# A change to a kernel

A Trainium2 kernel in Tile for eight cores. Each change is traced through the code before it is run; then its result is given, and at the end why.

## The inputs

From the reference program:

~~~python
D_MODEL = 1024
BATCH = 1
SEQ = 512
DEPTH = 2
CHUNK = 64
D_MIX = D_MODEL
CONV_CH = D_MIX // 4
CONV_WIDTH = 31
HEAD_DIM = 64
N_Q_HEADS = (D_MIX // 2) // HEAD_DIM
N_KV_HEADS = 2
Q_PER_KV = N_Q_HEADS // N_KV_HEADS
ATTN_WIDTH = N_Q_HEADS * HEAD_DIM
KV_WIDTH = N_KV_HEADS * HEAD_DIM
WINDOW = 128
WINDOW_CHUNKS = WINDOW // CHUNK
ROPE_THETA = 500000.0
ROPE_DIM = HEAD_DIM // 4
GMLP_WIDTH = D_MIX // 4
GMLP_HEADS = 4
GMLP_HEAD_DIM = GMLP_WIDTH // GMLP_HEADS
GMLP_BLOCK = 128
OFF_CONV = 0
OFF_Q = OFF_CONV + 2 * CONV_CH
OFF_K = OFF_Q + ATTN_WIDTH
OFF_V = OFF_K + KV_WIDTH
OFF_GMLP = OFF_V + KV_WIDTH
D_IN = OFF_GMLP + 2 * GMLP_WIDTH
N_EXPERTS = 16
N_GROUPS = 4
EXPERTS_PER_GROUP = N_EXPERTS // N_GROUPS
TOP_K = 2
D_EXPERT = D_MODEL // 2
LN_EPS = 1e-5
DN_ALPHA = (2 * DEPTH) ** 0.25
DN_BETA = (8 * DEPTH) ** -0.25
kernel_name = 'hybrid_conv_swa_gmlp_moe_block'
_drawn_inputs = setup_float32
def setup_float32(seed: int = 0) -> dict:
    key = jax.random.key(0)
    ks = jax.random.split(key, 24)
    f32 = jnp.float32
    def nrm(k, shape, scale):
        return jax.random.normal(k, shape, f32) * scale
    return {
        'x': nrm(ks[0], (BATCH, SEQ, D_MODEL), 1.0),
        'w_in': nrm(ks[1], (DEPTH, D_MODEL, D_IN), D_MODEL ** -0.5),
        'b_in': nrm(ks[2], (DEPTH, D_IN), 0.02),
        'conv_w': nrm(ks[3], (DEPTH, CONV_WIDTH, CONV_CH), CONV_WIDTH ** -0.5),
        'conv_b': nrm(ks[4], (DEPTH, CONV_CH), 0.02),
        'conv_ln_g': 1.0 + nrm(ks[5], (DEPTH, CONV_CH), 0.02),
        'conv_ln_b': nrm(ks[6], (DEPTH, CONV_CH), 0.02),
        'attn_sinks': nrm(ks[7], (DEPTH, N_Q_HEADS), 0.5),
        'gmlp_ln_g': 1.0 + nrm(ks[8], (DEPTH, GMLP_WIDTH), 0.02),
        'gmlp_ln_b': nrm(ks[9], (DEPTH, GMLP_WIDTH), 0.02),
        'gmlp_w_s': nrm(ks[10], (DEPTH, GMLP_HEADS, GMLP_BLOCK, GMLP_BLOCK), GMLP_BLOCK ** -0.5),
        'gmlp_b_s': 1.0 + nrm(ks[11], (DEPTH, GMLP_HEADS, GMLP_BLOCK), 0.02),
        'w_out': nrm(ks[12], (DEPTH, D_MIX, D_MODEL), (D_MIX ** -0.5) * DN_BETA),
        'b_out': nrm(ks[13], (DEPTH, D_MODEL), 0.02),
        'ln_mix_g': 1.0 + nrm(ks[14], (DEPTH, D_MODEL), 0.02),
        'ln_mix_b': nrm(ks[15], (DEPTH, D_MODEL), 0.02),
        'w_router': nrm(ks[16], (D_MODEL, N_EXPERTS), D_MODEL ** -0.5),
        'router_bias': nrm(ks[17], (N_EXPERTS,), 0.01),
        'exp_w_gate': nrm(ks[18], (DEPTH, N_EXPERTS, D_MODEL, D_EXPERT), D_MODEL ** -0.5),
        'exp_w_up': nrm(ks[19], (DEPTH, N_EXPERTS, D_MODEL, D_EXPERT), D_MODEL ** -0.5),
        'exp_w_down': nrm(ks[20], (DEPTH, N_EXPERTS, D_EXPERT, D_MODEL), (D_EXPERT ** -0.5) * DN_BETA),
        'ln_ffn_g': 1.0 + nrm(ks[21], (DEPTH, D_MODEL), 0.02),
        'ln_ffn_b': nrm(ks[22], (DEPTH, D_MODEL), 0.02),
    }
def setup_float32(seed=0):
    import zlib
    import numpy as np
    out = dict(_drawn_inputs(seed))
    spreads = {}
    factors = {'conv_b': 3.059,
     'conv_ln_g': 4.06,
     'conv_ln_b': 5.261,
     'attn_sinks': 29.626,
     'gmlp_ln_g': 5.831,
     'gmlp_ln_b': 7.469,
     'gmlp_b_s': 5.387}
    for name, (base, spread) in spreads.items():
        noise = np.random.default_rng([zlib.crc32(name.encode()), seed]).standard_normal(out[name].shape)
        drawn = base * np.exp(spread * noise) if base else spread * noise
        out[name] = __import__('jax').numpy.asarray(drawn.astype(out[name].dtype))
    for name, factor in factors.items():
        out[name] = (out[name] * factor).astype(out[name].dtype)
    return out
def setup_inputs():
    return {k: jnp.asarray(v).astype(jnp.bfloat16) for k, v in setup_float32(0).items()}
~~~

## The kernel

This version passes the check below.

~~~python
import numpy as np
import ml_dtypes
from concourse import mybir
import concourse.bass as bass
BF = mybir.dt.bfloat16
F32 = mybir.dt.float32
FH = mybir.dt.float16
ACT = mybir.ActivationFunctionType
ALU = mybir.AluOpType
AX = mybir.AxisListType
RG = [list(range(8))]
ALPHA = 4.0 ** 0.25
EPS = 1e-5
ES = ("core_a", "core_b", "hbm")
def input_shard_spec():
    e = (None, ES, None, None)
    return {"exp_w_gate": e, "exp_w_up": e, "exp_w_down": e}
def _consts():
    p = np.arange(128)
    ident = np.eye(128, dtype=np.float32)
    swp = np.zeros((128, 128), np.float32)
    for m in range(128):
        d = m % 64
        if d < 8:
            swp[m + 8, m] = 1.0
        elif d < 16:
            swp[m - 8, m] = 1.0
    ustr = (p[:, None] < p[None, :]).astype(np.float32)
    iota = np.broadcast_to(np.arange(384)[None, :], (128, 384)).astype(np.float32)
    half = ((p[:, None] % 64 == p[None, :] % 64) / 1024.0).astype(np.float32)
    cb = np.concatenate([ident, swp, ustr, iota, half], axis=1).astype(np.float16)
    d = p % 64
    inv = np.power(np.float32(500000.0), -np.arange(8, dtype=np.float32) / np.float32(8.0))
    rope = np.zeros((8, 128, 770), np.float32)
    for c in range(8):
        own = 64 * c + np.arange(64)
        pos = np.concatenate([own, own, own, own, own - 64, own]).astype(np.float32)
        ang = pos[None, :] * inv[np.minimum(d, 15) % 8][:, None]
        rot = (d < 16)[:, None]
        rope[c, :, 0:384] = np.where(rot, np.cos(ang), 1.0)
        sgn = np.where(d < 8, -1.0, 1.0)[:, None]
        rope[c, :, 384:768] = np.where(rot, sgn * np.sin(ang), 0.0)
        rope[c, :, 768] = 1.0 if c > 0 else 0.0
        rope[c, :, 769] = float(c % 2)
    return cb, rope.astype(np.float16)
def kernel(tc, ins, outs):
    nc = tc.nc
    V, S, G, T, SP = nc.vector, nc.scalar, nc.gpsimd, nc.tensor, nc.sync
    pid = nc.partition_id()
    par = pid % 2
    prv = (pid + 7) % 8
    cb_np, rope_np = _consts()
    cb_d = nc.inline_tensor(cb_np, name="cb_tab")
    rope_d = nc.inline_tensor(rope_np, name="rope_tab")
    x_d = ins["x"][0]
    out_d = outs[0][0]
    from contextlib import ExitStack
    with ExitStack() as st:
        cp = st.enter_context(tc.sbuf_pool(name="cp", bufs=1))
        wp = st.enter_context(tc.sbuf_pool(name="wp", bufs=1))
        ap_ = st.enter_context(tc.sbuf_pool(name="act", bufs=1))
        sm = st.enter_context(tc.sbuf_pool(name="sm", bufs=2))
        pp = st.enter_context(tc.psum_pool(name="pp", bufs=8))
        def ps(shape, dt=F32, name="ps"):
            return pp.tile(shape, dt, tag="ps", name=name)
        def mm(out, lhsT, rhs, start, stop, skip=False):
            return T.matmul(out, lhsT=lhsT, rhs=rhs, start=start, stop=stop, skip_group_check=skip)
        xown = ap_.tile([128, 512], BF, name="xown0")
        xprv = ap_.tile([128, 512], BF, name="xprv0")
        for h in range(2):
            SP.dma_start(out=xown[h * 64:h * 64 + 64, :], in_=x_d[bass.ds(pid * 64, 64), h * 512:h * 512 + 512])
            S.dma_start(out=xprv[h * 64:h * 64 + 64, :], in_=x_d[bass.ds(prv * 64, 64), h * 512:h * 512 + 512])
        cb = cp.tile([128, 896], FH, name="cb")
        SP.dma_start(out=cb[:], in_=cb_d[:, :])
        cw = cp.tile([31, 2, 256], BF, name="cw")
        S.dma_start(out=cw[:], in_=ins["conv_w"].rearrange("l k c -> k l c"))
        rows_bin = cp.tile([1, 2, 1792], BF, name="rows_bin")
        S.dma_start(out=rows_bin[:], in_=ins["b_in"][None, :, :])
        prm = cp.tile([12, 128], BF, name="prm")
        for i, nm in enumerate(("conv_ln_g", "conv_ln_b", "gmlp_ln_g")):
            S.dma_start(out=prm[i * 4:i * 4 + 4, :], in_=ins[nm].rearrange("l (c p) -> (l c) p", p=128))
        ident, swp, ustr = (cb[:, i * 128:i * 128 + 128] for i in range(3))
        iota = cb[:, 384:768]
        rope = cp.tile([128, 770], FH, name="rope")
        sink = cp.tile([128, 2, 4], BF, name="sink")
        rows_cb = cp.tile([1, 2, 256], BF, name="rows_cb")
        wsraw = ap_.tile([64, 8, 128], BF, name="wsraw", tag="big2")
        rows_bs = cp.tile([1, 8, 64], BF, name="rows_bs")
        glb = cp.tile([128, 2, 256], BF, name="glb")
        rows_bo = cp.tile([1, 2, 1024], BF, name="rows_bo")
        wr = cp.tile([128, 8, 16], BF, name="wr")
        rbias = cp.tile([64, 16], BF, name="rbias")
        small = [
            (rope[:], rope_d[bass.ds(pid, 1)].rearrange("o p a -> (o p) a")),
            (rows_cb[:], ins["conv_b"][None, :, :]),
            (sink[0:64], ins["attn_sinks"][None, :, 0:4].broadcast_to([64, 2, 4])),
            (sink[64:128], ins["attn_sinks"][None, :, 4:8].broadcast_to([64, 2, 4])),
            (wsraw[:], ins["gmlp_w_s"][:, :, bass.ds(par * 64, 64), :].rearrange("l h i j -> i (l h) j")),
            (rows_bs[:], ins["gmlp_b_s"][:, :, bass.ds(par * 64, 64)].rearrange("l h i -> (l h) i")[None, :, :]),
            (glb[:], ins["gmlp_ln_b"][None, :, :].broadcast_to([128, 2, 256])),
            (rows_bo[:], ins["b_out"][None, :, :]),
        ]
        LNP = {}
        def load_ln(l):
            lnp = cp.tile([128, 4, 512], BF, name=f"lnp{l}")
            for i, nm in enumerate(("ln_mix_g", "ln_mix_b", "ln_ffn_g", "ln_ffn_b")):
                for h in range(2):
                    SP.dma_start(out=lnp[h * 64:h * 64 + 64, i, :], in_=ins[nm][l:l + 1, h * 512:h * 512 + 512].broadcast_to([64, 512]))
            LNP[l] = lnp
        def load_win(l, extra=(), gate=None):
            win = wp.tile([128, 8, 1792], BF, tag="win", name=f"win{l}")
            if gate is not None:
                G.tensor_copy(win[0:1, :, 0:1], gate.broadcast_to([1, 8, 1]))
            extra = list(extra)
            for k in range(8):
                SP.dma_start(out=win[:, k], in_=ins["w_in"][l, k * 128:k * 128 + 128, :])
                if extra:
                    o, i = extra.pop(0)
                    SP.dma_start(out=o, in_=i)
            for o, i in extra:
                SP.dma_start(out=o, in_=i)
            return win
        def load_wo(l, gate=None):
            wo = wp.tile([128, 8, 1024], BF, tag="wo", name=f"wo{l}")
            if gate is not None:
                G.tensor_copy(wo[0:1, :, 0:1], gate.broadcast_to([1, 8, 1]))
            SP.dma_start(out=wo[:, 0:2], in_=ins["w_out"][l, 0:256].rearrange("(k p) f -> p k f", p=128))
            SP.dma_start(out=wo[:, 6:8], in_=ins["w_out"][l, 768:1024].rearrange("(k p) f -> p k f", p=128))
            for j in range(2):
                SP.dma_start(out=wo[j * 64:j * 64 + 64, 2:6], in_=ins["w_out"][l, 256 + j * 256:512 + j * 256].rearrange("(i p) f -> p i f", p=64))
            return wo
        EXPN = {"wg": ("exp_w_gate", 8, 512), "wu": ("exp_w_up", 8, 512), "wd": ("exp_w_down", 4, 1024)}
        def load_exp(l, which, gate=None):
            nm, kk, ff = EXPN[which]
            w = wp.tile([128, 2, kk, ff], BF, name=f"{nm}{l}", tag=nm)
            if gate is not None:
                G.tensor_copy(w[0:1, :, 0:kk:kk // 2, 0:1], gate.broadcast_to([1, 2, 2, 1]))
            for e in range(2):
                src = ins[nm][l, e].rearrange("(k p) f -> p k f", p=128)
                for q in range(2):
                    SP.dma_start(out=w[:, e, q * kk // 2:(q + 1) * kk // 2], in_=src[:, q * kk // 2:(q + 1) * kk // 2])
            return w
        win0 = load_win(0, small)
        W = {0: (win0, load_wo(0))}
        load_ln(0)
        SP.dma_start(out=wr[:], in_=ins["w_router"].rearrange("(k p) e -> p k e", p=128))
        SP.dma_start(out=rbias[:], in_=ins["router_bias"][None, :].broadcast_to([64, 16]))
        X = {0: {"wg": load_exp(0, "wg"), "wu": load_exp(0, "wu")}}
        identb = cp.tile([128, 128], BF, name="identb")
        V.tensor_copy(identb[:], ident)
        half = cp.tile([128, 128], F32, name="half")
        V.tensor_copy(half[:], cb[:, 768:896])
        onesr = cp.tile([1, 512], BF, name="onesr")
        V.memset(onesr[:], 1.0)
        onesh = cp.tile([128, 128], FH, name="onesh")
        V.memset(onesh[:], 1.0)
        RG8 = cp.tile([64, 8], F32, name="RG8")
        V.memset(RG8[:], -1e30)
        onesf = cp.tile([128, 1], F32, name="onesf")
        V.memset(onesf[:], 1.0 / 256.0)
        mhalf = cp.tile([128, 1], F32, name="mhalf")
        V.memset(mhalf[:], -0.5)
        epsr = cp.tile([1, 2], F32, name="epsr")
        V.memset(epsr[:, 0:1], 0.0)
        V.memset(epsr[:, 1:2], EPS)
        onesr32 = cp.tile([1, 128], F32, name="onesr32")
        V.memset(onesr32[:], 1.0)
        identf = cp.tile([64, 64], F32, name="identf")
        V.tensor_copy(identf[:], ident[0:64, 0:64])
        nsink = cp.tile([128, 2, 4], F32, name="nsink")
        V.tensor_scalar_mul(nsink[:], sink[:], -1.0)
        qbd = cp.tile([128, 4, 2, 64], FH, name="qbd")
        V.memset(qbd[:], 0.0)
        pt = ps([128, 12], BF, "prmT")
        T.transpose(pt[:], prm[:], identb[0:12, 0:12])
        prc = cp.tile([128, 12], F32, name="prc")
        V.tensor_scalar_mul(prc[:], pt[:], 0.5)
        pw = ps([128, 2, 2, 32], BF, "cwT")
        for l in range(2):
            for c in range(2):
                T.transpose(pw[:, l, c, 0:31], cw[:, l, c * 128:c * 128 + 128], identb[0:31, 0:31])
        cwT = cp.tile([128, 2, 2, 32], F32, name="cwT")
        V.tensor_scalar_mul(cwT[:, :, :, 0:31], pw[:, :, :, 0:31], 0.5)
        DIAG = {}
        def build_diag(l, after=(None, None, None)):
            dg = wp.tile([128, 2, 31, 128], BF, name=f"diag{l}", tag="diag")
            DIAG[l] = dg
            vi, si, gi = after
            for eng, ins_, lst in ((V, vi, range(0, 31)), (S, si, range(31, 49)), (G, gi, range(49, 62))):
                def emit():
                    for n in lst:
                        c, k = n // 31, n % 31
                        w = cwT[:, l, c, k:k + 1]
                        if eng is S:
                            S.activation(dg[:, c, k, :], identb[:], ACT.Copy, scale=w)
                        else:
                            eng.tensor_scalar(dg[:, c, k, :], identb[:], w, 1.0, op0=ALU.mult, op1=ALU.mult)
                if ins_ is None:
                    emit()
                else:
                    with tc.issue_after(ins_.ins):
                        emit()
        flags = cp.tile([128, 2], F32, name="flags")
        V.tensor_copy(flags[:], rope[:, 768:770])
        maskr = cp.tile([1, 4, 128], BF, name="maskr")
        V.memset(maskr[:], 0.0)
        V.tensor_scalar(maskr[:, :, 0:64], onesr[:, 0:256].rearrange("o (a b) -> o a b", a=4), flags[0:1, 0:1], 1.0, op0=ALU.mult, op1=ALU.subtract)
        V.tensor_scalar_mul(maskr[:, :, 0:64], maskr[:, :, 0:64], 1e30)
        wsb = ap_.tile([64, 8, 128], BF, name="wsb", tag="big1")
        V.tensor_scalar_mul(wsb[:, :, 0:64], wsraw[:, :, 0:64], flags[0:64, 1:2])
        V.tensor_copy(wsb[:, :, 64:128], wsraw[:, :, bass.ds(par * 64, 64)])
        wT = cp.tile([128, 8, 64], BF, name="wT")
        gB = cp.tile([128, 2, 2, 64], F32, name="gB")
        def gmlp_setup(step):
            if step == 0:
                pws = ps([128, 8, 64], BF, "pws")
                for i in range(8):
                    T.transpose(pws[:, i, :], wsb[:, i, :], identb[0:64, 0:64])
                V.tensor_copy(wT[:], pws[:])
                return
            pgb = ps([128, 2, 2, 64], F32, "pgb")
            for l in range(2):
                for h in range(4):
                    o = pgb[(h % 2) * 64:(h % 2) * 64 + 64, l, h // 2, :]
                    mm(o, glb[:, l, h * 64:h * 64 + 64], wT[:, l * 4 + h, :], True, False, True)
                    mm(o, onesr[:, 0:64], rows_bs[:, l * 4 + h, :], False, True, True)
            V.tensor_scalar_mul(gB[:], pgb[:], 0.5)
        def transpose_x(xT, src, off, dt, idn):
            p = ps([128, 4, 2, 64], dt, "xTp")
            for k in range(4):
                T.transpose(p[:, k].rearrange("p a b -> p (a b)"), src[:, k * 128:k * 128 + 128], idn)
            V.tensor_copy(xT[:, 0:4, off:off + 64], p[:, :, 0, :])
            S.copy(xT[:, 4:8, off:off + 64], p[:, :, 1, :])
        def ln_tail(z, s2, n, l, gi, xo):
            pst = ps([128, 2], F32, "pst")
            mm(pst[:], onesr32[:], epsr[:], True, False)
            for c in range(n):
                mm(pst[:], half[:], s2[:, c, :], False, c == n - 1)
            nv = sm.tile([128, 1], F32, name="nv")
            ms = sm.tile([128, 1], F32, name="ms")
            V.tensor_copy(ms[:], pst[:, 0:1])
            V.scalar_tensor_tensor(nv[:], ms[:], ms[:], pst[:, 1:2], op0=ALU.mult, op1=ALU.subtract, reverse1=True)
            rs = sm.tile([128, 1], F32, name="rs")
            G.tensor_tensor(rs[:], nv[:], mhalf[:], op=ALU.pow)
            V.scalar_tensor_tensor(z[:], z[:], ms[:], LNP[l][:, gi, :], op0=ALU.subtract, op1=ALU.mult)
            V.scalar_tensor_tensor(xo[:], z[:], rs[:], LNP[l][:, gi + 1, :], op0=ALU.mult, op1=ALU.add)
        def bcast(pairs, key, pat, sizes=None):
            with tc.collective(replica_groups=RG, shared_outs=[o for o, _ in pairs], sems=len(pairs)) as cc:
                incs = []
                for (o, i), s in zip(pairs, cc.sems):
                    incs.append(cc.remote_dma_broadcast_einops(o, i, remote_sem=s, sizes=sizes, **{key: pat}))
                for (o, i), s, n in zip(pairs, cc.sems, incs):
                    cc.wait_inc(s, n, acquire=[o])
        def mixing(l, xown, get_prv):
            win, wo = W[l]
            diag = DIAG.get(l)
            rb = rows_bin[:, l, :]
            dt, idn = (BF, identb[:]) if l == 0 else (FH, ident)
            OWN, PRV, ALL, HAL = slice(64, 128), slice(0, 64), slice(0, 128), slice(32, 128)
            xT = ap_.tile([128, 8, 128], dt, name="xT", tag="xT")
            transpose_x(xT, xown, 64, dt, idn)
            if l == 0:
                transpose_x(xT, get_prv(), 0, dt, idn)
            qk = ps([128, 384], F32, "qk")
            ag = ps([128, 4, 128], F32, "ag")
            uv = ps([128, 384], F32, "uv")
            vps = ps([128, 128], F32, "vps")
            C, K = True, False
            qcol = lambda i, j: slice(512 + (j * 4 + i) * 64, 576 + (j * 4 + i) * 64)
            g_q = [(qk[j * 64:j * 64 + 64, i * 64:i * 64 + 64], qcol(i, j), OWN, C) for i in range(4) for j in range(2)]
            g_u = [(uv[:, c * 64:c * 64 + 64], slice(1280 + c * 128, 1408 + c * 128), OWN, C) for c in range(2)]
            g_k = [(qk[:, 256:384], slice(1024, 1152), ALL, C)]
            g_ag = [(ag[:, i, 0:96], slice(i * 128, i * 128 + 128), HAL, C) for i in range(4)]
            g_gv = [(uv[:, 128:384], slice(1536, 1792), ALL, K)]
            g_v = [(vps[:], slice(1152, 1280), ALL, K)]
            def run(items, k, first=False, last=False):
                for n, (o, cs, ts, ch) in enumerate(items):
                    a, b = (rb[:, cs], onesr[:, ts]) if k < 0 else (win[:, k, cs], xT[:, k, ts])
                    if not ch:
                        a, b = b, a
                    mm(o, a, b, first and n == 0, last, True)
            run(g_k + g_q, -1, True)
            run(g_ag, -1, True)
            run(g_gv + g_u, -1, True)
            run(g_v, -1, True)
            if l == 0:
                for k in range(8):
                    run(g_k + g_q + g_ag + g_gv + g_u + g_v, k, False, k == 7)
                    if k == 0:
                        build_diag(0)
                        diag = DIAG[0]
                    if k == 5:
                        gmlp_setup(0)
                    if k == 6:
                        gmlp_setup(1)
            else:
                for k in range(8):
                    run(g_q, k, False, k == 7)
                own = [
                    [(ag[:, i, 32:96], slice(i * 128, i * 128 + 128), OWN, C) for i in range(4)],
                    g_u + [(uv[64:128, 128:384], slice(1536, 1792), OWN, K)],
                    [(vps[64:128, :], slice(1152, 1280), OWN, K)],
                    [(qk[:, 320:384], slice(1024, 1152), OWN, C)],
                ]
                for it in own:
                    for k in range(8):
                        run(it, k, False, k == 7)
            qkq = ap_.tile([128, 256], FH, name="qkq", tag="qkq")
            S.copy(qkq[:], qk[:, 0:256])
            swq = ps([128, 256], F32, "swq")
            mm(swq[:], swp, qkq[:], True, True)
            t1 = ap_.tile([128, 256], FH, name="t1", tag="t1")
            V.tensor_tensor(t1[:], qkq[:], rope[:, 0:256], op=ALU.mult)
            t2 = ap_.tile([128, 256], FH, name="t2", tag="t2")
            V.tensor_tensor(t2[:], swq[:], rope[:, 384:640], op=ALU.mult)
            for j in range(2):
                sl = slice(j * 64, j * 64 + 64)
                V.tensor_tensor(qbd[sl, :, j, :], t1[sl].rearrange("p (i q) -> p i q", q=64), t2[sl].rearrange("p (i q) -> p i q", q=64), op=ALU.add)
            if l > 0:
                transpose_x(xT, get_prv(), 0, dt, idn)
                prv_ = [
                    [(qk[:, 256:320], slice(1024, 1152), PRV, C)],
                    [(ag[:, i, 0:32], slice(i * 128, i * 128 + 128), slice(32, 64), C) for i in range(4)],
                    [(uv[0:64, 128:384], slice(1536, 1792), PRV, K)],
                    [(vps[0:64, :], slice(1152, 1280), PRV, K)],
                ]
                for it in prv_:
                    for k in range(8):
                        run(it, k, False, k == 7)
            qkk = ap_.tile([128, 128], FH, name="qkk", tag="qkk")
            S.copy(qkk[:], qk[:, 256:384])
            swk = ps([128, 128], F32, "swk")
            mm(swk[:], swp, qkk[:], True, True)
            t1k = ap_.tile([128, 128], FH, name="t1k", tag="t1k")
            V.tensor_tensor(t1k[:], qkk[:], rope[:, 256:384], op=ALU.mult)
            t2k = ap_.tile([128, 128], FH, name="t2k", tag="t2k")
            V.tensor_tensor(t2k[:], swk[:], rope[:, 640:768], op=ALU.mult)
            kr = ap_.tile([128, 128], FH, name="kr", tag="kr")
            V.tensor_tensor(kr[:], t1k[:], t2k[:], op=ALU.add)
            th = ap_.tile([128, 2, 96], F32, name="th", tag="th")
            S.activation(th[:], ag[:, 2:4, 0:96], ACT.Tanh, scale=0.5)
            glu = ap_.tile([128, 2, 96], FH, name="glu", tag="glu")
            V.scalar_tensor_tensor(glu[:], th[:], 1.0, ag[:, 0:2, 0:96], op0=ALU.add, op1=ALU.mult)
            V.tensor_scalar_mul(glu[:, :, 0:32], glu[:, :, 0:32], flags[:, 0:1])
            vsb = ap_.tile([128, 128], FH, name="vsb", tag="vsb")
            S.copy(vsb[:], vps[:])
            sq = ap_.tile([128, 384], F32, name="sq", tag="sq")
            S.activation(sq[:], uv[:], ACT.Square, scale=0.044715 ** 0.5)
            V.scalar_tensor_tensor(sq[:], sq[:], 1.0, uv[:], op0=ALU.add, op1=ALU.mult)
            S.activation(sq[:], sq[:], ACT.Tanh, scale=0.7978845608028654)
            cat = ap_.tile([128, 8, 64], FH, name="cat", tag="cat")
            sc = ps([128, 4, 128], F32, "sc")
            mm(sc[:].rearrange("p a b -> p (a b)"), onesr[:, 0:128], maskr[:].rearrange("o a b -> o (a b)"), True, False, True)
            for i in range(4):
                mm(sc[:, i, :], qbd[:, i].rearrange("p a b -> p (a b)"), kr[:], False, True, True)
            cv = ps([128, 2, 64], F32, "cv")
            for c in range(2):
                mm(cv[:, c, :], rows_cb[:, l, c * 128:c * 128 + 128], onesr[:, 0:64], True, False, True)
                for k in range(31):
                    mm(cv[:, c, :], diag[:, c, k, :], glu[:, c, 2 + k:66 + k], False, k == 30, True)
            nmx = sm.tile([128, 4], F32, name="nmx")
            V.tensor_reduce(nmx[:], sc[:], axis=AX.X, op=ALU.max, negate=True)
            nm = sm.tile([128, 4], F32, name="nm")
            V.scalar_tensor_tensor(nm[:], nmx[:], 0.125, nsink[:, l, :], op0=ALU.mult, op1=ALU.min)
            uvs = ap_.tile([128, 384], F32, name="uvs", tag="uvs")
            V.scalar_tensor_tensor(uvs[:], sq[:], 1.0, uv[:], op0=ALU.add, op1=ALU.mult)
            g6 = sm.tile([128, 6], F32, name="g6")
            V.bn_stats(g6[:], uvs[:, 128:384])
            gmv = sm.tile([128, 2], F32, name="gmv")
            V.bn_aggr(gmv[:], g6[:])
            V.tensor_single_scalar(gmv[:, 1:2], gmv[:, 1:2], 4.0 * EPS, op=ALU.add)
            G.tensor_tensor(gmv[:, 1:2], gmv[:, 1:2], mhalf[:], op=ALU.pow)
            vh = ap_.tile([128, 256], FH, name="vh", tag="vh")
            V.tensor_scalar(vh[:], uvs[:, 128:384], gmv[:, 0:1], gmv[:, 1:2], op0=ALU.subtract, op1=ALU.mult)
            es = sm.tile([128, 4], F32, name="es")
            V.tensor_tensor(es[:], sink[:, l, :], nm[:], op=ALU.add)
            den = sm.tile([128, 4], F32, name="den")
            pr = ap_.tile([128, 4, 128], FH, name="pr", tag="pr")
            for i in range(4):
                S.activation(pr[:, i, :], sc[:, i, :], ACT.Exp, bias=nm[:, i:i + 1], scale=0.125, accum_out=den[:, i:i + 1])
            S.activation(es[:], es[:], ACT.Exp)
            cs = ap_.tile([128, 2, 2, 64], F32, name="cs", tag="cs")
            V.tensor_copy(cs[:, 0], cv[:])
            S.activation(cs[:, 1], cv[:], ACT.Square)
            cst = ps([64, 2], F32, "cst")
            mm(cst[:], onesr32[:, 0:64], epsr[:], True, False, True)
            for q in range(2):
                for c in range(2):
                    mm(cst[:, q:q + 1], cs[:, q, c, :], onesf[:, 0:1], False, c == 1, True)
            sv = ps([128, 2, 64], F32, "sv")
            for h in range(4):
                mm(sv[(h % 2) * 64:(h % 2) * 64 + 64, h // 2, :], vh[:, h * 64:h * 64 + 64], wT[:, l * 4 + h, :], True, True, True)
            gm = ap_.tile([128, 2, 64], F32, name="gm", tag="gm")
            for c in range(2):
                V.scalar_tensor_tensor(gm[:, c, :], sv[:, c, :], prc[:, 8 + l * 2 + c:9 + l * 2 + c], gB[:, l, c, :], op0=ALU.mult, op1=ALU.add)
            V.tensor_tensor(cat[:, 6:8, :], gm[:], uvs[:, 0:128].rearrange("p (c q) -> p c q", q=64), op=ALU.mult)
            V.tensor_tensor(den[:], den[:], es[:], op=ALU.add)
            V.reciprocal(den[:], den[:])
            for i in range(4):
                if i % 2 == 0:
                    V.tensor_scalar_mul(pr[:, i, :], pr[:, i, :], den[:, i:i + 1])
                else:
                    S.activation(pr[:, i, :], pr[:, i, :], ACT.Copy, scale=den[:, i:i + 1])
            cmr = sm.tile([64, 2], F32, name="cmr")
            V.tensor_copy(cmr[:, 0:1], cst[:, 0:1])
            cva = sm.tile([64, 1], F32, name="cva")
            V.scalar_tensor_tensor(cva[:], cmr[:, 0:1], cmr[:, 0:1], cst[:, 1:2], op0=ALU.mult, op1=ALU.subtract, reverse1=True)
            G.tensor_tensor(cmr[:, 1:2], cva[:], mhalf[0:64], op=ALU.pow)
            pT = ps([128, 4, 128], FH, "pT")
            for i in range(4):
                T.transpose(pT[:, i, :], pr[:, i, :], ident)
            pTs = ap_.tile([128, 4, 128], FH, name="pTs", tag="pTs")
            V.tensor_copy(pTs[:, 0:2], pT[:, 0:2])
            S.copy(pTs[:, 2:4], pT[:, 2:4])
            cbc = ps([128, 2, 64], F32, "cbc")
            for q in range(2):
                mm(cbc[:, q, :], cmr[:, q:q + 1].broadcast_to([64, 128]), identf[0:64, :], True, True, True)
            oT = ps([128, 4, 64], F32, "oT")
            for j in range(2):
                mm(oT[j * 64:j * 64 + 64], vsb[:, j * 64:j * 64 + 64], pTs[:, :, j * 64:j * 64 + 64], True, True, True)
            S.copy(cat[:, 2:6, :], oT[:])
            bc = lambda q: cbc[:, q:q + 1, :].broadcast_to([128, 2, 64])
            V.tensor_tensor(cs[:, 0], cs[:, 0], bc(0), op=ALU.subtract)
            V.tensor_tensor(cs[:, 0], cs[:, 0], bc(1), op=ALU.mult)
            for c in range(2):
                V.tensor_scalar(cs[:, 0, c, :], cs[:, 0, c, :], prc[:, l * 2 + c:l * 2 + c + 1], prc[:, 4 + l * 2 + c:5 + l * 2 + c], op0=ALU.mult, op1=ALU.add)
            S.activation(cs[:, 1], cs[:, 0], ACT.Tanh)
            V.scalar_tensor_tensor(cat[:, 0:2, :], cs[:, 1], 1.0, cs[:, 0], op0=ALU.add, op1=ALU.mult)
            mo = ps([128, 512], F32, "mo")
            for h in range(2):
                o = mo[h * 64:h * 64 + 64, :]
                mm(o, onesr[:, 0:64], rows_bo[:, l, h * 512:h * 512 + 512], True, False, True)
            ORD = (6, 7, 2, 3, 4, 5, 0, 1)
            for k in ORD:
                for h in range(2):
                    mm(mo[h * 64:h * 64 + 64, :], cat[:, k, :], wo[:, k, h * 512:h * 512 + 512], False, k == ORD[-1], True)
            z = ap_.tile([128, 512], F32, name="z", tag="z")
            s2 = sm.tile([128, 2, 2], F32, name="s2")
            zq = ap_.tile([128, 512], BF, tag="zq", name="zq")
            for c in range(2):
                sl = slice(c * 256, c * 256 + 256)
                V.scalar_tensor_tensor(z[:, sl], xown[:, sl], ALPHA, mo[:, sl], op0=ALU.mult, op1=ALU.add, accum_out=s2[:, c, 0:1])
                S.activation(zq[:, sl], z[:, sl], ACT.Square, accum_out=s2[:, c, 1:2])
            x1 = ap_.tile([128, 512], FH, name="x1", tag="x1")
            ln_tail(z, s2, 2, l, 0, x1)
            return x1
        def router(x1):
            xr = ap_.tile([128, 4, 128], FH, name="xr", tag="xr")
            p = ps([128, 4, 128], FH, "xrp")
            for k in range(4):
                T.transpose(p[:, k, :], x1[:, k * 128:k * 128 + 128], ident)
            S.copy(xr[:], p[:])
            lg = ps([64, 16], F32, "lg")
            for h in range(2):
                for k in range(4):
                    mm(lg[:], xr[:, k, h * 64:h * 64 + 64], wr[:, h * 4 + k, :], h + k == 0, h + k == 4)
            mx = sm.tile([64, 1], F32, name="rmx")
            V.tensor_reduce(mx[:], lg[:], axis=AX.X, op=ALU.max, negate=True)
            ex = sm.tile([64, 16], F32, name="rex")
            den = sm.tile([64, 1], F32, name="rden")
            S.activation(ex[:], lg[:], ACT.Exp, bias=mx[:], accum_out=den[:])
            V.reciprocal(den[:], den[:])
            sel = sm.tile([64, 4, 4], F32, name="sel")
            selv = sel[:].rearrange("p a b -> p (a b)")
            V.scalar_tensor_tensor(selv, ex[:], den[:], rbias[:], op0=ALU.mult, op1=ALU.add)
            pm = sm.tile([64, 2, 4, 2], F32, name="pm")
            V.tensor_tensor(pm[:, 0], sel[:, :, 0:4:2], sel[:, :, 1:4:2], op=ALU.max)
            V.tensor_tensor(pm[:, 1], sel[:, :, 0:4:2], sel[:, :, 1:4:2], op=ALU.add)
            t1 = sm.tile([64, 4], F32, name="rt1")
            V.tensor_tensor(t1[:], pm[:, 0, :, 0], pm[:, 0, :, 1], op=ALU.add)
            t2 = sm.tile([64, 4], F32, name="rt2")
            V.tensor_tensor(t2[:], pm[:, 1, :, 0], pm[:, 1, :, 1], op=ALU.max)
            gs8 = RG8
            V.tensor_tensor(gs8[:, 0:4], t1[:], t2[:], op=ALU.max)
            g8 = sm.tile([64, 8], F32, name="g8")
            V.max(g8[:], gs8[:])
            gi = sm.tile([64, 8], mybir.dt.uint32, name="gi")
            V.max_index(gi[:], g8[:], gs8[:])
            gif = sm.tile([64, 1], F32, name="gif")
            V.tensor_copy(gif[:], gi[:, 0:1])
            pen = sm.tile([64, 4], F32, name="pen")
            V.tensor_scalar(pen[:], iota[0:64, 0:4], gif[:], -1e30, op0=ALU.not_equal, op1=ALU.mult)
            mk = sm.tile([64, 4, 4], F32, name="mk")
            V.tensor_tensor(mk[:], sel[:], pen[:, :, None].broadcast_to([64, 4, 4]), op=ALU.add)
            mkv = mk[:].rearrange("p a b -> p (a b)")
            e8 = sm.tile([64, 8], F32, name="e8")
            V.max(e8[:], mkv)
            ei = sm.tile([64, 8], mybir.dt.uint32, name="ei")
            V.max_index(ei[:], e8[:], mkv)
            eif = sm.tile([64, 2], F32, name="eif")
            V.tensor_copy(eif[:], ei[:, 0:2])
            ma = sm.tile([64, 16], F32, name="ma")
            V.tensor_scalar(ma[:], iota[0:64, 0:16], eif[:, 0:1], None, op0=ALU.is_equal)
            V.scalar_tensor_tensor(ma[:], iota[0:64, 0:16], eif[:, 1:2], ma[:], op0=ALU.is_equal, op1=ALU.add)
            gt = sm.tile([64, 16], F32, name="gt")
            sg = sm.tile([64, 1], F32, name="sg")
            V.scalar_tensor_tensor(gt[:], ma[:], 1.0, ex[:], op0=ALU.mult, op1=ALU.mult, accum_out=sg[:])
            V.reciprocal(sg[:], sg[:])
            V.tensor_scalar_mul(gt[:], gt[:], sg[:])
            return gt
        def moe(l, x1):
            wg, wu = X[l]["wg"], X[l]["wu"]
            xall = ap_.tile([128, 4, 1024], FH, name="xall", tag="big1")
            bcast([(xall[:, :, h * 512:h * 512 + 512], x1[h * 64:h * 64 + 64, :]) for h in range(2)], "repeat", "R (j p) f -> S (R p) j f", dict(p=16))
            gt = router(x1)
            gall = ap_.tile([128, 4, 16], F32, name="gall", tag="gall")
            bcast([(gall[:], gt[:])], "repeat", "R (j p) f -> S (R p) j f", dict(p=16))
            if l == 0:
                X[0]["wd"] = load_exp(0, "wd", gall[0:1, 0, 15:16])
                g1 = gall[0:1, 0:1, 15:16]
                win1 = load_win(1, (), g1)
                W[1] = (win1, load_wo(1, g1))
                load_ln(1)
            wd = X[l]["wd"]
            gsel = sm.tile([128, 2, 4], F32, name="gsel")
            V.tensor_copy(gsel[:].rearrange("p e j -> p j e"), gall[:, :, bass.ds(pid * 2, 2)])
            mk = sm.tile([128, 2, 4], FH, name="mkb")
            V.tensor_single_scalar(mk[:, 0], gsel[:, 0], 0.0, op=ALU.is_gt)
            V.tensor_scalar(mk[:, 1], gsel[:, 1], 0.0, -1.0, op0=ALU.is_gt, op1=ALU.mult)
            pos = ps([128, 2, 4], F32, "pos")
            mm(pos[:], ustr, mk[:], True, False, True)
            for s in range(1, 4):
                mm(pos[:, :, s:4], onesh[:], mk[:, :, 0:4 - s], False, s == 3, True)
            ghl = sm.tile([128, 2, 4, 2], FH, name="ghl")
            G.tensor_copy(ghl[:, :, :, 0], gsel[:])
            gi = G.tensor_tensor(ghl[:, :, :, 1], gsel[:], ghl[:, :, :, 0], op=ALU.subtract)
            pm = sm.tile([128, 2, 4], F32, name="posm")
            V.tensor_scalar(pm[:, 0], mk[:, 0], -4096.0, 4096.0, op0=ALU.mult, op1=ALU.add)
            V.tensor_scalar(pm[:, 1], mk[:, 1], 4096.0, 4479.0, op0=ALU.mult, op1=ALU.add)
            V.tensor_tensor(pm[:], pm[:], pos[:], op=ALU.add)
            P = ap_.tile([128, 4, 384], FH, name="P", tag="P")
            for j in range(4):
                for e in range(2):
                    V.tensor_scalar(P[:, j, e * 192:e * 192 + 192], iota[:, e * 192:e * 192 + 192], pm[:, e, j:j + 1], None, op0=ALU.is_equal)
            xg = ap_.tile([128, 8, 384], FH, name="xg", tag="xg")
            for m in range(8):
                p = ps([128, 384], F32, "xgp")
                for j in range(4):
                    mm(p[:], xall[:, j, m * 128:m * 128 + 128], P[:, j, :], j == 0, j == 3)
                if m % 2 == 0:
                    si = S.copy(xg[:, m, :], p[:])
                else:
                    vi = V.tensor_copy(xg[:, m, :], p[:])
            PT = ap_.tile([128, 3, 4, 128], FH, name="PT", tag="PT")
            for t in range(3):
                ptp = ps([128, 4, 128], FH, "ptp")
                for j in range(4):
                    T.transpose(ptp[:, j, :], P[:, j, t * 128:t * 128 + 128], ident)
                if t == 1:
                    S.copy(PT[:, t], ptp[:])
                else:
                    V.tensor_copy(PT[:, t], ptp[:])
            gsp = ps([128, 3, 2], F32, "gsp")
            for (t, lo, hi, c0, e) in ((0, 0, 128, 0, 0), (1, 0, 64, 128, 0), (1, 64, 128, 192, 1), (2, 0, 128, 256, 1)):
                for j in range(4):
                    mm(gsp[lo:hi, t, :], P[:, j, c0:c0 + hi - lo], ghl[:, e, j, :], j == 0, j == 3, True)
            gsl = sm.tile([128, 3], F32, name="gsl")
            V.tensor_reduce(gsl[:], gsp[:], axis=AX.X, op=ALU.add)
            V.tensor_scalar_mul(gsl[:], gsl[:], 0.5)
            he = ap_.tile([128, 2, 4, 192], FH, name="he", tag="he")
            for e in range(2):
                for fh in range(2):
                    pg = ps([128, 2, 192], F32, "pg")
                    pu = ps([128, 2, 192], F32, "pu")
                    for (pt_, w) in ((pg, wg), (pu, wu)):
                        for fi in range(2):
                            f = fh * 2 + fi
                            for k in range(8):
                                mm(pt_[:, fi, :], w[:, e, k, f * 128:f * 128 + 128], xg[:, k, e * 192:e * 192 + 192], k == 0, k == 7)
                    tt = ap_.tile([128, 2, 192], F32, name="tt", tag="tt")
                    S.activation(tt[:], pg[:], ACT.Tanh, scale=0.5)
                    V.scalar_tensor_tensor(tt[:], tt[:], 1.0, pg[:], op0=ALU.add, op1=ALU.mult)
                    V.tensor_tensor(he[:, e, fh * 2:fh * 2 + 2], tt[:], pu[:], op=ALU.mult)
            if l == 0:
                build_diag(1, (vi, si, gi))
            yg = ap_.tile([128, 3, 1024], FH, name="yg", tag="yg")
            for t in (0, 1, 2):
                for h in range(2):
                    p = ps([128, 512], F32, "ygp")
                    for f in range(4):
                        rhs = [wd[:, e, f, h * 512:h * 512 + 512] for e in range(2)]
                        if t == 0:
                            mm(p[:], he[:, 0, f, 0:128], rhs[0], f == 0, f == 3)
                        elif t == 2:
                            mm(p[:], he[:, 1, f, 64:192], rhs[1], f == 0, f == 3)
                        else:
                            mm(p[0:64], he[:, 0, f, 128:192], rhs[0], f == 0, f == 3, True)
                            mm(p[64:128], he[:, 1, f, 0:64], rhs[1], f == 0, f == 3, True)
                    if h == 0:
                        S.activation(yg[:, t, 0:512], p[:], ACT.Copy, scale=gsl[:, t:t + 1])
                    else:
                        V.tensor_scalar_mul(yg[:, t, 512:1024], p[:], gsl[:, t:t + 1])
            ysb = ap_.tile([128, 4, 1024], FH, name="ysb", tag="big1")
            rr = ap_.tile([128, 8, 512], FH, name="rr", tag="big2")
            z = ap_.tile([128, 512], F32, name="z", tag="z")
            zq = ap_.tile([128, 512], BF, tag="zq", name="zq")
            s2 = sm.tile([128, 2, 2], F32, name="s2")
            PIECES = [(h, c) for h in range(2) for c in range(2)]
            for h, c in PIECES:
                o0 = h * 512 + c * 256
                for j2 in range(2):
                    p = ps([128, 2, 256], F32, "yp")
                    for ji in range(2):
                        for t in range(3):
                            mm(p[:, ji, :], PT[:, t, j2 * 2 + ji, :], yg[:, t, o0:o0 + 256], t == 0, t == 2)
                    if j2 == 0:
                        S.copy(ysb[:, j2 * 2:j2 * 2 + 2, o0:o0 + 256], p[:])
                    else:
                        V.tensor_copy(ysb[:, j2 * 2:j2 * 2 + 2, o0:o0 + 256], p[:])
            bcast([(rr[h * 64:h * 64 + 64, :, c * 256:c * 256 + 256], ysb[:, :, h * 512 + c * 256:h * 512 + c * 256 + 256]) for h, c in PIECES], "rearrange", "R (S p) j f -> S (j p) R f", dict(p=16))
            if l == 0:
                X[1] = {"wg": load_exp(1, "wg", rr[64:65, 7, 511:512])}
            fs = [ps([128, 512], F32, "fs") for _ in range(2)]
            for h, c in PIECES:
                sl, cl = slice(h * 64, h * 64 + 64), slice(c * 256, c * 256 + 256)
                for R in range(8):
                    mm(fs[h][sl, cl], ident[sl, sl], rr[sl, R, cl], R == 0, R == 7, True)
                V.scalar_tensor_tensor(z[sl, cl], x1[sl, cl], ALPHA, fs[h][sl, cl], op0=ALU.mult, op1=ALU.add, accum_out=s2[sl, c, 0:1])
                S.activation(zq[sl, cl], z[sl, cl], ACT.Square, accum_out=s2[sl, c, 1:2])
            x2 = ap_.tile([128, 512], FH if l == 0 else BF, name="x2", tag="x2")
            ln_tail(z, s2, 2, l, 2, x2)
            return x2
        st.enter_context(tc.manual_schedule(engines={mybir.EngineType.PE}))
        x1 = mixing(0, xown, lambda: xprv)
        x2 = moe(0, x1)
        xa2 = ap_.tile([128, 8, 512], FH, name="xa2", tag="big2")
        bcast([(xa2[:], x2[:])], "repeat", "R p f -> S p R f")
        X[1]["wu"] = load_exp(1, "wu", xa2[0:1, 7, 511:512])
        X[1]["wd"] = load_exp(1, "wd", xa2[0:1, 7, 510:511])
        def get_prv():
            xp2 = ap_.tile([128, 512], FH, name="xp2")
            V.tensor_copy(xp2[:], xa2[:, bass.ds(prv, 1), :].rearrange("p o f -> p (o f)"))
            return xp2
        x1 = mixing(1, x2, get_prv)
        x2 = moe(1, x1)
        xa3 = ap_.tile([128, 8, 512], BF, name="xa3", tag="big2")
        bcast([(xa3[h * 64:h * 64 + 64], x2[h * 64:h * 64 + 64]) for h in range(2)], "repeat", "R p f -> S p R f")
        for h in range(2):
            eng = SP if h == 0 else S
            eng.dma_start(out=out_d[:, h * 512:h * 512 + 512].rearrange("(r t) f -> t r f", t=64), in_=xa3[h * 64:h * 64 + 64])
~~~

## The check

Each version is built for the chip and then run in the instruction-level simulator with its race detector on. The run must end, and the outputs must be finite and agree with the reference within bounds. A version can fail by a data race, a semaphore race, a deadlock, NaN or inf, wrong values, a read of memory that it has not written, or a refusal by the build. The simulator fills memory that was never written with NaN and refuses most reads of bytes that still belong to an earlier tile. Tile gives a tile its slot at its first write; tiles of one tag take their slots in the order in which the code first writes them, while other ready work may be reordered; a deadlock over slots is found when the kernel is built.

## Change 1, to the kernel above

~~~diff
--- before.py
+++ after.py
@@ -60,7 +60,14 @@
         wp = st.enter_context(tc.sbuf_pool(name="wp", bufs=1))
         ap_ = st.enter_context(tc.sbuf_pool(name="act", bufs=1))
         sm = st.enter_context(tc.sbuf_pool(name="sm", bufs=2))
-        pp = st.enter_context(tc.psum_pool(name="pp", bufs=8))
+        pp = st.enter_context(tc.psum_pool(name="pp", bufs=7))
+        pw_ = st.enter_context(tc.psum_pool(name="pw", bufs=1))
+        wsrc = cp.tile([128, 256], FH, name="wsrc")
+        V.memset(wsrc[:], 0.0)
+        wbank = pw_.tile([128, 256], F32, name="wbank")
+        def warm(n):
+            for _ in range(n):
+                T.matmul(wbank[:], lhsT=wsrc[:, 0:128], rhs=wsrc[:], start=True, stop=True)
         def ps(shape, dt=F32, name="ps"):
             return pp.tile(shape, dt, tag="ps", name=name)
         def mm(out, lhsT, rhs, start, stop, skip=False):
@@ -171,6 +178,7 @@
         V.tensor_scalar_mul(nsink[:], sink[:], -1.0)
         qbd = cp.tile([128, 4, 2, 64], FH, name="qbd")
         V.memset(qbd[:], 0.0)
+        warm(28)
         pt = ps([128, 12], BF, "prmT")
         T.transpose(pt[:], prm[:], identb[0:12, 0:12])
         prc = cp.tile([128, 12], F32, name="prc")
@@ -232,10 +240,12 @@
             V.tensor_copy(xT[:, 0:4, off:off + 64], p[:, :, 0, :])
             S.copy(xT[:, 4:8, off:off + 64], p[:, :, 1, :])
         def ln_tail(z, s2, n, l, gi, xo):
+            warm(5)
             pst = ps([128, 2], F32, "pst")
             mm(pst[:], onesr32[:], epsr[:], True, False)
             for c in range(n):
                 mm(pst[:], half[:], s2[:, c, :], False, c == n - 1)
+            warm(9)
             nv = sm.tile([128, 1], F32, name="nv")
             ms = sm.tile([128, 1], F32, name="ms")
             V.tensor_copy(ms[:], pst[:, 0:1])
@@ -291,8 +301,6 @@
                         diag = DIAG[0]
                     if k == 5:
                         gmlp_setup(0)
-                    if k == 6:
-                        gmlp_setup(1)
             else:
                 for k in range(8):
                     run(g_q, k, False, k == 7)
@@ -317,6 +325,7 @@
                 sl = slice(j * 64, j * 64 + 64)
                 V.tensor_tensor(qbd[sl, :, j, :], t1[sl].rearrange("p (i q) -> p i q", q=64), t2[sl].rearrange("p (i q) -> p i q", q=64), op=ALU.add)
             if l > 0:
+                warm(6)
                 transpose_x(xT, get_prv(), 0, dt, idn)
                 prv_ = [
                     [(qk[:, 256:320], slice(1024, 1152), PRV, C)],
@@ -394,6 +403,9 @@
             for c in range(2):
                 V.scalar_tensor_tensor(gm[:, c, :], sv[:, c, :], prc[:, 8 + l * 2 + c:9 + l * 2 + c], gB[:, l, c, :], op0=ALU.mult, op1=ALU.add)
             V.tensor_tensor(cat[:, 6:8, :], gm[:], uvs[:, 0:128].rearrange("p (c q) -> p c q", q=64), op=ALU.mult)
+            warm(2)
+            if l == 0:
+                gmlp_setup(1)
             V.tensor_tensor(den[:], den[:], es[:], op=ALU.add)
             V.reciprocal(den[:], den[:])
             for i in range(4):
@@ -412,6 +424,7 @@
             pTs = ap_.tile([128, 4, 128], FH, name="pTs", tag="pTs")
             V.tensor_copy(pTs[:, 0:2], pT[:, 0:2])
             S.copy(pTs[:, 2:4], pT[:, 2:4])
+            warm(3)
             cbc = ps([128, 2, 64], F32, "cbc")
             for q in range(2):
                 mm(cbc[:, q, :], cmr[:, q:q + 1].broadcast_to([64, 128]), identf[0:64, :], True, True, True)
@@ -426,6 +439,7 @@
                 V.tensor_scalar(cs[:, 0, c, :], cs[:, 0, c, :], prc[:, l * 2 + c:l * 2 + c + 1], prc[:, 4 + l * 2 + c:5 + l * 2 + c], op0=ALU.mult, op1=ALU.add)
             S.activation(cs[:, 1], cs[:, 0], ACT.Tanh)
             V.scalar_tensor_tensor(cat[:, 0:2, :], cs[:, 1], 1.0, cs[:, 0], op0=ALU.add, op1=ALU.mult)
+            warm(2)
             mo = ps([128, 512], F32, "mo")
             for h in range(2):
                 o = mo[h * 64:h * 64 + 64, :]
@@ -454,6 +468,7 @@
             for h in range(2):
                 for k in range(4):
                     mm(lg[:], xr[:, k, h * 64:h * 64 + 64], wr[:, h * 4 + k, :], h + k == 0, h + k == 4)
+            warm(26)
             mx = sm.tile([64, 1], F32, name="rmx")
             V.tensor_reduce(mx[:], lg[:], axis=AX.X, op=ALU.max, negate=True)
             ex = sm.tile([64, 16], F32, name="rex")
~~~

### Trace

1. The diff, hunk by hunk.
- Pools: `pp` goes from 8 slots to 7. A new PSUM pool `pw` with one slot holds `wbank` [128, 256] fp32. A new `wsrc` [128, 256] fp16 in `cp` is set to zero on the vector engine. `warm(n)` issues n matmuls from `wsrc` into `wbank`.
- `warm(28)` before the `prmT` transpose.
- `ln_tail`: `warm(5)` before `pst`, `warm(9)` after its last matmul.
- The layer 0 projection loop loses `if k == 6: gmlp_setup(1)`.
- The layer 1 branch before `transpose_x(xT, get_prv(), ...)` gets `warm(6)`.
- After the write of `cat[:, 6:8, :]`: `warm(2)`, and `if l == 0: gmlp_setup(1)`. This touches `pgb` (tag `ps`), `wT`, `glb`, `rows_bs`, `gB`.
- `warm(3)` before `cbc`, `warm(2)` before `mo`, `warm(26)` after the router logits.

2. Are the operands of `warm` legal? `lhsT=wsrc[:, 0:128]` is [128, 128] fp16 and `rhs=wsrc[:]` is [128, 256] fp16, so the output is [128, 256] fp32. That is 1024 bytes per partition in one bank of 2048. Both inputs start at partition 0 in SBUF, and the output is PSUM. `V.memset(wsrc[:], 0.0)` comes before the first call and writes all of `wsrc`. The operands hold.

3. Can the flags of a warm matmul hurt an open accumulation? `ln_tail` places `warm(5)` before `pst` opens its group and `warm(9)` after `stop`. The call before `transpose_x` in layer 1 does fall inside open groups: `qk`, `ag`, `uv` and `vps` have had their bias matmuls but their previous-chunk columns are not yet accumulated. The Trainium skill's PSUM page states that a first matmul clears the written bits of the 2 KiB bank that holds its output, on the quadrants it writes, and only of that bank. `wbank` comes from its own pool, and PSUM tiles are padded to a bank, so no `pp` tile lies there. The bits of the open groups stay set.

4. Do repeated warm matmuls collide with a reader? No line reads `wbank`. All writers are the tensor engine, with the full 128-row operand and so one row tile; the matmuls write in issue order. Nothing is left to order here.

5. Do 7 slots plus 1 fit, and do 7 suffice? 7 + 1 = 8 banks, the whole PSUM. Layer 0 projection: `qk`, `ag`, `uv`, `vps` are held, and `pws` is a fifth; `pgb` is no longer a sixth there. Then `swq` is added, giving at most six. Before `swk`, `pws` has been read out by `V.tensor_copy(wT[:], pws[:])`. Later `sc`, `cv`, `cst`, `sv` are four; `uv` is released after the `uvs` write, `qk`, `ag` and `vps` by their copies.

6. Layer 1 in the middle: `qk`, `ag`, `uv`, `vps`, `swq` and `xTp` make six. In the expert part `pg` and `pu` alternate, with two or three further tiles in flight. At the tail, two `fs` tiles plus `pst` are three, and the `yp` tiles release by copies. Each older holder is released by an instruction already written ahead of the next request, so no slot cycle shows.

7. Space: `wsrc` adds 512 bytes per partition to `cp`. The growth is small, so no sum is formed.

8. Now the moved `gmlp_setup(1)`. It is the only place that writes `gB`: `V.tensor_scalar_mul(gB[:], pgb[:], 0.5)`. `gB` is declared by `gB = cp.tile([128, 2, 2, 64], F32, name="gB")`, with no memset. A search of the code for other writers of `gB` gives none.

9. Who reads `gB`, and when? In `mixing` the line is `V.scalar_tensor_tensor(gm[:, c, :], sv[:, c, :], prc[...], gB[:, l, c, :], op0=ALU.mult, op1=ALU.add)`, inside `for c in range(2)`. The changed text runs in this order for l = 0:
- `gmlp_setup(0)` at k = 5 writes `wT`.
- `sv` is computed from `vh` and `wT`.
- c = 0 reads `gB[:, 0, 0, :]`, 64 fp32 per partition.
- c = 1 reads `gB[:, 0, 1, :]`.
- `cat[:, 6:8, :]` is written from `gm`.
- `warm(2)`.
- `gmlp_setup(1)` computes `pgb` and writes `gB`.

So both reads of layer 0 are traced ahead of the sole write.

10. Could the scheduler put the write first? Dependencies are recorded from the access history in the order in which the instructions are traced. At the read there is no earlier writer, so no read-after-write edge exists. At the write, the two earlier readers give a write-after-read edge that holds the write behind them. The order read, then write is thus fixed, not a matter of luck.

11. Is there any earlier trip that fills it? `mixing(0, ...)` is the first call, and `gmlp_setup` is called nowhere outside `mixing`. The setup code above calls neither step. For l = 1 the condition `if l == 0` skips it, but by then `gB` holds both layers, since the body loops `for l in range(2)`. Only layer 0 is hit.

12. What do the bytes hold? `gB` has bufs=1 with its own default tag in `cp`, and nothing was written under it. A slot is given at the first write, which lies after this read, so the tile has no valid content when `gm` wants it. If the address were resolved anyway, the bytes would be the NaN fill, and `gm` would go on through `cat` and `mo` into the output. How the builder treats a read ahead of any write is not shown in the printed lines; by substance it is a read of unwritten memory.

13. Remaining places: `warm(3)`, `warm(2)` before `mo` and `warm(26)` touch only `wbank` and `wsrc`. `warm` is defined ahead of every caller. The inputs of the moved `pgb` matmuls, `glb`, `wT`, `onesr` and `rows_bs`, are all written by then.

14. Weighing: the warm matmuls, the smaller pool and the flags close. The moved block leaves layer 0 reading `gB` before its only writer, on every schedule. The forecast is a failure by a read of never-written memory, met in the first `mixing` call. NaN downstream would be the second form of the same fault, and a refusal by the build a third.

Verdict before the run: it reads memory that it has not written, or goes out of bounds (chance of passing: 3 in 100).

### Result

The version read memory that it had not written, or went out of bounds.

~~~text
concourse.bass_interp.WorkerFailure: Worker process crashed during simulation: 1 (exit code 1), 2 (exit code 1), 3 (exit code 1), 4 (exit code 1), 5 (exit code 1), 6 (exit code 1), 7 (exit code 1), 8 (exit code 1)
Worker 1 raised RuntimeError: Attempt to read data for sbuf tensor gB_264 (id: 45) accessed memory that's uninitialized
(The other workers' errors are in this exception's `raised`, and on stderr.)
~~~

## Trying a fix

Step 9 found this fault. `gB_264` in worker 1's message is `gB`, read by the layer 0 `gm` lines ahead of `gmlp_setup(1)`, its only writer. The call must precede `gm`; just before `sv` it stays outside the projection loop.

~~~diff
--- before.py
+++ after.py
@@ -397,4 +397,6 @@
                 for c in range(2):
                     mm(cst[:, q:q + 1], cs[:, q, c, :], onesf[:, 0:1], False, c == 1, True)
+            if l == 0:
+                gmlp_setup(1)
             sv = ps([128, 2, 64], F32, "sv")
             for h in range(4):
@@ -405,6 +407,4 @@
             V.tensor_tensor(cat[:, 6:8, :], gm[:], uvs[:, 0:128].rearrange("p (c q) -> p c q", q=64), op=ALU.mult)
             warm(2)
-            if l == 0:
-                gmlp_setup(1)
             V.tensor_tensor(den[:], den[:], es[:], op=ALU.add)
             V.reciprocal(den[:], den[:])
~~~

Both layers of `gB` are written before the first `gm` read, giving a true read-after-write edge. `wT` is ready from step 0 of the setup. The new risk is slots: `sc`, `cv`, `cst`, `pgb` and `sv` need five of seven, and `uv` at most a sixth. No holder needs later tensor work to be released, so a cycle is unlikely. A fault hidden behind the first read, in the warm matmuls or later phases, remains the smaller risk. Chance of passing: 92 in 100.

The patched version passed the check.

The run confirms the cause: with the call ahead of `sv`, the read of `gB` is no longer refused, and no second fault showed; the patched version was not run on a chip. The patch cures the fault, since the value now exists before its use. It gives up only the call's place after `warm(2)`, between the `cat[:, 6:8, :]` write and the `den` lines. The seven slots, the `warm` calls and the shorter projection loop stay.

## Why change 1 failed

The rule comes from the code and the message: Tile orders conflicting accesses as they are written, and here the read of `gB` ahead of its only write is refused as uninitialized. Before the change, the call at `k == 6` stood ahead of `gm`.

A chip would likely give wrong values too (not run). It raises no such error by anything printed, and layer 0 would add whatever bytes lay in SBUF. Layer 1 would find `gB` filled.

The trace in hindsight. Steps 8 to 11 decided it.

Step 12 is false in "`gm` would go on through `cat` and `mo` into the output": the address was resolved, and the read itself was refused, so no NaN travelled. Step 5 is false in "`qk`, `ag` and `vps` by their copies": `ag` is released by the Tanh activation and the `glu` `V.scalar_tensor_tensor`. Its later count of four also leaves out the moved `pgb`, a fifth tile beside them. Step 6 is false in "Each older holder is released by an instruction already written ahead of the next request": when `swk` is requested, the last reads of `ag`, `uv` and `vps` are still to be written, and it is the free slots that serve the request.

Step 12 left open how a read ahead of any write is treated. The result settles that: the build let it through and the simulator stopped it. The patched version, which keeps the seven slots and the `warm` calls, bears out the conclusions of steps 2 to 6, in the simulator only.

To carry over. When a one-time setup call is moved later, list every tile it writes and find the first read of each in traced order. Tile does not move a sole write ahead of a read that is written before it.
